# A change to a kernel

A Trainium2 kernel in Tile for eight cores. Each change is traced through the code before it is run; then its result is given, and at the end why.

## The inputs

From the reference program:

~~~python
D_MODEL = 2048
BATCH = 1
SEQ = 256
DEPTH = 2
EPS = 1e-6
MLA_HEADS = 8
MLA_Q_RANK = 512
MLA_KV_RANK = 256
MLA_NOPE = 128
MLA_ROPE = 64
MLA_V = 128
MLA_OUT = MLA_HEADS * MLA_V
ROPE_BASE = 10000.0
Q_BLOCK = 128
SSD_HEADS = 8
SSD_HEAD_DIM = 64
SSD_GROUPS = 2
SSD_STATE = 128
SSD_CONV = 4
SSD_CHUNK = 128
SSD_INNER = SSD_HEADS * SSD_HEAD_DIM
SSD_CONV_DIM = SSD_INNER + 2 * SSD_GROUPS * SSD_STATE
GLA_HEADS = 4
GLA_HEAD_K = 64
GLA_HEAD_V = 128
GLA_GATE_RANK = 16
GLA_GATE_TAU = 16.0
GLA_CHUNK = 64
GLA_KD = GLA_HEADS * GLA_HEAD_K
GLA_VD = GLA_HEADS * GLA_HEAD_V
D_FF = 5632
FFN_CONV = 3
D_MIX = MLA_OUT + SSD_INNER + GLA_VD
IN_SIZES = (MLA_Q_RANK, MLA_KV_RANK, MLA_ROPE,
            SSD_INNER, SSD_CONV_DIM, SSD_HEADS,
            GLA_KD, GLA_KD, GLA_VD, GLA_GATE_RANK, GLA_VD)
D_IN = MLA_Q_RANK + MLA_KV_RANK + MLA_ROPE + SSD_INNER + SSD_CONV_DIM + SSD_HEADS + 2 * GLA_KD + 2 * GLA_VD + GLA_GATE_RANK
~~~

The reference program's inputs, by name, type and shape, before any split over the cores:

~~~text
x: bfloat16 [1, 256, 2048]
attn_norm: bfloat16 [2, 2048]
w_in: bfloat16 [2, 2048, 3928]
mla_q_norm: bfloat16 [2, 512]
mla_w_uq: bfloat16 [2, 512, 1536]
mla_kv_norm: bfloat16 [2, 256]
mla_w_ukv: bfloat16 [2, 256, 2048]
ssd_conv_w: bfloat16 [2, 4, 1024]
ssd_conv_b: bfloat16 [2, 1024]
ssd_dt_bias: bfloat16 [2, 8]
ssd_a_log: bfloat16 [2, 8]
ssd_d: bfloat16 [2, 8]
ssd_norm: bfloat16 [2, 512]
gla_w_gk: bfloat16 [2, 16, 256]
gla_b_gk: bfloat16 [2, 256]
gla_norm: bfloat16 [2, 128]
w_out: bfloat16 [2, 2048, 2048]
ffn_norm: bfloat16 [2, 2048]
ffn_w_gate: bfloat16 [2, 2048, 5632]
ffn_w_up: bfloat16 [2, 2048, 5632]
ffn_dw_w: bfloat16 [2, 3, 5632]
ffn_dw_b: bfloat16 [2, 5632]
ffn_w_down: bfloat16 [2, 5632, 2048]
final_norm: bfloat16 [2048]
~~~

## The kernel

This version passes the check below.

~~~python
import numpy as np
import concourse.bass as bass
from concourse import mybir
BF = mybir.dt.bfloat16
F32 = mybir.dt.float32
H = mybir.dt.float16
ACTF = mybir.ActivationFunctionType
ALU = mybir.AluOpType
AXL = mybir.AxisListType
AX = ("core_a", "core_b", "hbm")
G8 = [list(range(8))]
NEG = -1.0e30
def input_shard_spec():
    return {
        "x": (None, None, AX),
        "attn_norm": (None, AX),
        "ffn_norm": (None, AX),
        "final_norm": (AX,),
        "mla_w_uq": (None, None, AX),
        "mla_w_ukv": (None, None, AX),
        "w_out": (None, None, AX),
        "ffn_w_gate": (None, None, AX),
        "ffn_w_up": (None, None, AX),
        "ffn_dw_w": (None, None, AX),
        "ffn_dw_b": (None, AX),
        "ffn_w_down": (None, AX, None),
    }
def _consts():
    import ml_dtypes
    p = np.arange(128)
    ident = np.eye(128, dtype=np.float32)
    fi = np.zeros((128, 128), np.float32)
    for i in range(128):
        fi[i, i % 64] = 1.0
        fi[i, 64 + i % 64] = 1.0
    mlaneg = np.where(p[None, :] <= p[:, None], 0.0, NEG).astype(np.float32)
    m01 = (p[:, None] <= p[None, :]).astype(np.float32)
    selrot = np.zeros((128, 128), np.float32)
    for i in range(64):
        selrot[40 + i, i] = 1.0
        if i < 32:
            selrot[40 + 32 + i, 64 + i] = -1.0
        else:
            selrot[40 + i - 32, 64 + i] = 1.0
    mn = np.where(m01 > 0, 0.0, NEG).astype(np.float32)
    MN = np.concatenate([mn, np.zeros((128, 128), np.float32), mn], axis=1)
    ca = np.concatenate([ident, np.ones((128, 256), np.float32)], axis=1)
    cb = np.concatenate([fi, mlaneg, m01, selrot, MN], axis=1)
    inv = 10000.0 ** (-np.arange(0, 64, 2, dtype=np.float32) / np.float32(64))
    ang = np.arange(256, dtype=np.float32)[:, None] * inv[None, :].astype(np.float32)
    cos, sin = np.cos(ang).T, np.sin(ang).T
    rope = np.concatenate([cos, cos, sin, sin], axis=0).astype(np.float32)
    mm = np.zeros((8, 128, 2), np.float32)
    for r in range(8):
        for q in range(104):
            c = 104 * r + q
            if c < 512:
                mm[r, q, 0] = 1.0
            elif c < 768:
                mm[r, q, 1] = 1.0
    return [t.astype(ml_dtypes.bfloat16) for t in (ca, cb, mm)] + [rope]
def kernel(tc, ins, outs):
    nc = tc.nc
    can, cbn, mmn, ropen = _consts()
    ca_d = nc.inline_tensor(can, name="cst_a")
    cb_d = nc.inline_tensor(cbn, name="cst_b")
    mm_d = nc.inline_tensor(mmn, name="cst_m")
    rp_d = nc.inline_tensor(ropen, name="cst_r")
    V, S, P, T, SP = nc.vector, nc.scalar, nc.gpsimd, nc.tensor, nc.sync
    pid = nc.partition_id()
    NOSYNC = mybir.DependencyInfo(mybir.DependencyClass.NoSync, mybir.DependencyReason.DATA)
    from contextlib import ExitStack
    with ExitStack() as es:
        cpool = es.enter_context(tc.sbuf_pool(name="cpool", bufs=1))
        wpool = es.enter_context(tc.sbuf_pool(name="wpool", bufs=1))
        rpool = es.enter_context(tc.sbuf_pool(name="rpool", bufs=1))
        kp = es.enter_context(tc.sbuf_pool(name="work", bufs=1))
        psp = es.enter_context(tc.psum_pool(name="ps", bufs=1))
        BIG = {"grow": "bigA", "YC": "bigA", "DS0": "bigA", "ob0": "bigA", "DS1": "bigB", "ob1": "bigB", "garg": "bigB"}
        def wk(shape, dt, name, bufs=1):
            return kp.tile(shape, dt, name=name, tag=BIG.get(name, name), bufs=bufs)
        def ps(name, dt=F32, tag="b"):
            w = 512 if dt == F32 else 1024
            return psp.tile([128, w], dt, name=name, tag=tag, bufs=6 if tag == "b" else 2)
        def mm(out, lhsT, rhs, start, stop):
            return T.matmul(out, lhsT=lhsT, rhs=rhs, start=start, stop=stop, skip_group_check=True)
        def after(b, a):
            tc.add_manual_dep(b.ins, a.ins.name, NOSYNC, reason="psum bank start order")
        act = S.activation
        xl = wk([128, 2, 256], BF, "xl")
        SP.dma_start(xl[:], ins["x"][0].rearrange("(t p) c -> p t c", p=128))
        CA = cpool.tile([128, can.shape[1]], BF, name="CA")
        S.dma_start(CA[:], ca_d[:, :])
        identb = CA[:, 0:128]
        onesb = CA[:, 128:384]
        ga0 = cpool.tile([128, 2], BF, name="ga0")
        S.dma_start(ga0[:], ins["attn_norm"][0, :].rearrange("(j p) -> p j", p=128), allow_slow_non_contiguous=True)
        PR = wk([27, 704], BF, "PR")
        wgk = cpool.tile([128, 2, 128], BF, name="wgk")
        grow = wk([1, 2, 832], BF, "grow")
        uqt = cpool.tile([128, 5, 256], BF, name="uqt")
        kvt = cpool.tile([128, 4, 256], BF, name="kvt")
        identh_t = cpool.tile([128, 128], H, name="identh")
        identh = identh_t[:]
        onesh_t = cpool.tile([128, 128], H, name="onesh")
        onesh = onesh_t[:]
        onesf_t = cpool.tile([128, 128], F32, name="onesf")
        onesf = onesf_t[:]
        cols = cpool.tile([128, 4], F32, name="cols")
        c16, qsc, mhalf = cols[:, 0:1], cols[:, 1:2], cols[:, 2:3]
        half4 = cpool.tile([128, 4], F32, name="half4")
        PRM = cpool.tile([128, 6, 27], F32, name="PRM")
        CB = cpool.tile([128, cbn.shape[1]], BF, name="CB")
        FI = CB[:, 0:128]
        mlaneg = CB[:, 128:256]
        m01 = CB[:, 256:384]
        selrot = CB[:, 384:512]
        MN = CB[:, 512:896]
        RP = cpool.tile([128, 256], F32, name="RP")
        rope = RP[:]
        U = cpool.tile([128, 256], F32, name="U")
        mmask = cpool.tile([128, 2], BF, name="mmask")
        cbr = cpool.tile([1, 2, 128], BF, name="cbr")
        spr = cpool.tile([1, 3, 2], BF, name="spr")
        sp3 = cpool.tile([128, 3, 2], F32, name="sp3")
        gcol = cpool.tile([128, 2], F32, name="gcol")
        dgk = cpool.tile([128, 2, 4, 128], BF, name="dgk")
        dsk = cpool.tile([128, 2, 64], BF, name="dsk")
        Acol = cpool.tile([128, 2], F32, name="Acol")
        def params_memset():
            V.memset(PR[:], 0.0)
            V.memset(wgk[:], 0.0)
            V.memset(grow[0:1, :, 768:832], 1.0)
            V.memset(uqt[:, 4, :], 0.0)
            V.memset(kvt[:], 0.0)
            V.memset(cols[0:64, 0:1], 0.0625)
            V.memset(cols[64:128, 0:1], -0.0625)
            V.memset(cols[0:64, 1:2], 0.125)
            V.memset(cols[64:128, 1:2], 1.0)
            V.memset(half4[:], -0.5)
            V.memset(gcol[:], 1.0)
            V.memset(onesh, 1.0)
            V.memset(onesf, 1.0)
        def params_load():
            d = P.dma_start
            d(wgk[104:120, :, 0:64], ins["gla_w_gk"][:, :, bass.ds((pid // 2) * 64, 64)].rearrange("l k n -> k l n"), allow_slow_non_contiguous=True)
            d(wgk[104:120, :, 64:128], ins["gla_w_gk"][:, :, bass.ds((pid // 2) * 64, 64)].rearrange("l k n -> k l n"), allow_slow_non_contiguous=True)
            d(grow[0:1, :, 0:512], ins["mla_q_norm"][:, :].unsqueeze(0))
            d(grow[0:1, :, 512:768], ins["mla_kv_norm"][:, :].unsqueeze(0))
            for l in range(2):
                d(PR[13 + 4 * l:17 + 4 * l, 0:64], ins["ssd_conv_w"][l, :, bass.ds(pid * 64 + 512, 64)])
                d(PR[13 + 4 * l:17 + 4 * l, 64:128], ins["ssd_conv_w"][l, :, bass.ds(pid * 64, 64)])
            d(PR[23:25, 0:64], ins["gla_b_gk"][:, bass.ds((pid // 2) * 64, 64)])
            d(PR[23:25, 64:128], ins["gla_b_gk"][:, bass.ds((pid // 2) * 64, 64)])
            d(cbr[0:1, :, 0:64], ins["ssd_conv_b"][:, bass.ds(pid * 64 + 512, 64)].unsqueeze(0))
            d(cbr[0:1, :, 64:128], ins["ssd_conv_b"][:, bass.ds(pid * 64, 64)].unsqueeze(0))
            for i, nm in enumerate(["ssd_dt_bias", "ssd_a_log", "ssd_d"]):
                d(spr[0:1, i, :], ins[nm][:, bass.ds(pid, 1)].rearrange("l o -> (l o)").unsqueeze(0), allow_slow_non_contiguous=True)
            d(mmask[:], mm_d[bass.ds(pid, 1), :, :].rearrange("o p c -> p (o c)"))
            d(PR[21:23, 0:64], ins["gla_norm"][:, bass.ds((pid % 2) * 64, 64)])
            d(PR[21:23, 64:128], ins["ssd_norm"][:, bass.ds(pid * 64, 64)])
            d(PR[8:10, 0:256], ins["attn_norm"][:, :])
            d(PR[10:12, 0:256], ins["ffn_norm"][:, :])
            d(PR[12:13, 0:256], ins["final_norm"][:].unsqueeze(0))
            for l in range(2):
                d(PR[3 * l:3 * l + 3, :], ins["ffn_dw_w"][l, :, :])
            d(PR[6:8, :], ins["ffn_dw_b"][:, :])
            S.dma_start(CB[:], cb_d[:, :])
            S.dma_start(RP[:], rp_d[:, :])
        def params_compute():
            V.tensor_copy(identh, identb)
            ppr = ps("ppr", BF)
            for m in range(6):
                n = 128 if m < 5 else 64
                T.transpose(ppr[0:n, 28 * m:28 * m + 27], PR[0:27, 128 * m:128 * m + n], identb[0:27, 0:27])
                V.tensor_copy(PRM[0:n, m, :], ppr[0:n, 28 * m:28 * m + 27])
            psr = ps("psr", tag="s")
            mm(psr[:, 0:6], onesb[0:1, 0:128], spr[0:1, :, :].rearrange("o a b -> o (a b)"), True, True)
            V.tensor_copy(sp3[:].rearrange("p a b -> p (a b)"), psr[:, 0:6])
            pgc = ps("pgc", tag="s")
            tpid = T.partition_id()
            for l in range(2):
                mm(pgc[0:104, l:l + 1], grow[0:1, l, bass.ds(tpid * 104, 104)], onesb[0:1, 0:1], True, True)
            V.tensor_copy(gcol[0:104, :], pgc[0:104, 0:2])
            act(Acol[:], sp3[:, 1, :], ACTF.Exp)
            for l in range(2):
                for k in range(4):
                    V.tensor_scalar(dgk[:, l, k, :], identb, PRM[:, 0, 13 + 4 * l + k:14 + 4 * l + k], None, op0=ALU.mult)
                V.tensor_scalar(dsk[64:128, l, :], identb[64:128, 64:128], sp3[64:128, 2, l:l + 1], None, op0=ALU.mult)
            V.tensor_copy(U[:, 0:128], m01)
            V.memset(U[:, 128:256], 1.0)
        W = {}
        def load_win(l):
            w1 = wpool.tile([128, 2, 8, 512], BF, name="w1", tag="w1", bufs=1)
            w2 = wpool.tile([128, 2, 8, 129], BF, name="w2", tag="w2", bufs=1)
            wi = ins["w_in"]
            def seg(dst, c0, n, j, slow=False):
                SP.dma_start(dst, wi[l, :, c0:c0 + n].rearrange("(r j p) n -> j p r n", j=2, p=128)[j] if isinstance(c0, int)
                             else wi[l, :, bass.ds(c0, n)].rearrange("(r j p) n -> j p r n", j=2, p=128)[j], allow_slow_non_contiguous=slow)
            for j in range(2):
                seg(w1[:, j, :, 384:488], pid * 104, 104, j)
                seg(w1[:, j, :, 488:504], 3400, 16, j)
                seg(w1[:, j, :, 0:64], (pid // 2) * 64 + 2376, 64, j)
                seg(w1[:, j, :, 64:128], (pid // 2) * 64 + 2632, 64, j)
                seg(w1[:, j, :, 256:320], pid * 64 + 1856, 64, j)
                seg(w1[:, j, :, 320:384], pid * 64 + 1344, 64, j)
                seg(w2[:, j, :, 0:64], pid * 64 + 2888, 64, j)
                seg(w2[:, j, :, 64:128], (pid + 1 - (pid % 2) * 2) * 64 + 2888, 64, j)
                seg(w2[:, j, :, 128:129], pid + 2368, 1, j, slow=True)
                seg(w1[:, j, :, 128:192], pid * 64 + 3416, 64, j)
                seg(w1[:, j, :, 192:256], pid * 64 + 832, 64, j)
            return w1, w2
        def load_mla(l):
            uq, kv = uqt, kvt
            for h in range(2):
                SP.dma_start(uq[0:104, 2 * h:2 * h + 2, 0:192], ins["mla_w_uq"][l, 208 * h:208 * h + 208, :].rearrange("(s p) n -> p s n", p=104))
            SP.dma_start(uq[0:96, 4, 0:192], ins["mla_w_uq"][l, 416:512, :])
            SP.dma_start(kv[96:104, 0, :], ins["mla_w_ukv"][l, 0:8, :])
            SP.dma_start(kv[0:104, 1:3, :], ins["mla_w_ukv"][l, 8:216, :].rearrange("(s p) n -> p s n", p=104))
            SP.dma_start(kv[0:40, 3, :], ins["mla_w_ukv"][l, 216:256, :])
            P.tensor_scalar(uq[0:104, :, 192:224], uq[0:104, :, 160:192], -1.0, None, op0=ALU.mult)
            P.tensor_copy(uq[0:104, :, 224:256], uq[0:104, :, 128:160])
            return uq, kv
        def load_wout(l):
            wo = wpool.tile([128, 16, 256], BF, name="wo", tag="wo", bufs=1)
            src = ins["w_out"]
            for h in range(2):
                SP.dma_start(wo[0:64, 4 * h:4 * h + 4, :], src[l, 1536 + 256 * h:1792 + 256 * h, :].rearrange("(r p) n -> p r n", p=64))
                SP.dma_start(wo[64:128, 4 * h:4 * h + 4, :], src[l, 1024 + 256 * h:1280 + 256 * h, :].rearrange("(r p) n -> p r n", p=64))
            for h in range(4):
                SP.dma_start(wo[:, 8 + 2 * h:10 + 2 * h, :], src[l, 256 * h:256 * h + 256, :].rearrange("(r p) n -> p r n", p=128))
            return wo
        def load_gu(l):
            gu = [wpool.tile([128, 4, 1408], BF, name="gu%d" % q, tag="gu%d" % q, bufs=1) for q in range(4)]
            for j in range(2):
                for r in range(8):
                    k0 = 256 * r + 128 * j
                    gt = gu[j * 2 + r // 4]
                    for h in range(2):
                        SP.dma_start(gt[:, r % 4, 352 * h:352 * h + 352], ins["ffn_w_gate"][l, k0:k0 + 128, 352 * h:352 * h + 352])
                    for h in range(2):
                        SP.dma_start(gt[:, r % 4, 768 + 320 * h:1088 + 320 * h], ins["ffn_w_up"][l, k0:k0 + 128, 320 * h:320 * h + 320])
                    if r % 4 == 3:
                        h = r // 4
                        SP.dma_start(gt[:, :, 704:768], ins["ffn_w_up"][l, 1024 * h:1024 * h + 1024, 640:704].rearrange("(r j p) n -> j p r n", j=2, p=128)[j])
            return gu
        def load_down(l):
            wd = [wpool.tile([128, 2048], BF, name="wd%d" % m, tag="wd%d" % m, bufs=1) for m in range(6)]
            for m in range(6):
                n = 128 if m < 5 else 64
                for h in range(4):
                    SP.dma_start(wd[m][0:n, 512 * h:512 * h + 512], ins["ffn_w_down"][l, 128 * m:128 * m + n, 512 * h:512 * h + 512])
            return wd
        X0 = [rpool.tile([128, 8, 256], H, name="X0%d" % j) for j in range(2)]
        X1 = [rpool.tile([128, 8, 256], H, name="X1%d" % j) for j in range(2)]
        SS0 = rpool.tile([128, 8, 4], F32, name="SS0")
        SS1 = rpool.tile([128, 8, 4], F32, name="SS1")
        MR = rpool.tile([128, 8, 256], H, name="MR")
        SSM = rpool.tile([128, 8, 4], F32, name="SSM")
        BC = rpool.tile([128, 8, 256], H, name="BC")
        YB = rpool.tile([128, 8, 256], H, name="YB")
        YA = rpool.tile([128, 8, 256], H, name="YA")
        SSY = rpool.tile([128, 8, 2], F32, name="SSY")
        DR = [YA, YB]
        recv = X0 + X1 + [SS0, SS1, MR, SSM, BC, YB, YA, SSY]
        NS = 40
        cc = es.enter_context(tc.collective(replica_groups=G8, shared_outs=[t[:] for t in recv], sems=NS))
        sems = list(cc.sems)
        def ag(out, in_, pat="R p f -> S p R f", how="repeat"):
            sem = sems.pop(0)
            inc = cc.remote_dma_broadcast_einops(out, in_, remote_sem=sem, **{how: pat})
            cc.wait_inc(sem, 16, acquire=[out])
        def send_x(Xb, j, xcol, gcl):
            xp = wk([128, 256], H, "xp%d" % j)
            V.tensor_scalar(xp[:], xcol, gcl, None, op0=ALU.mult)
            ag(Xb[j][:], xp[:])
            sq = wk([128, 256], BF, "sq%d" % j)
            act(sq[:], xcol, ACTF.Square)
            pss = ps("pss", tag="s")
            for t in range(2):
                mm(pss[:, t:t + 1], sq[:, 128 * t:128 * t + 128], onesb[:, 0:1], True, True)
            return pss
        def send_ss(SSb, pss_list):
            ssl = wk([128, 4], F32, "ssl")
            for j in range(2):
                V.tensor_copy(ssl[:, 2 * j:2 * j + 2], pss_list[j][:, 0:2])
            ag(SSb[:], ssl[:])
        def rstd(dst, src, scale, name):
            n = src.shape[-1]
            ve = wk([128, 4], F32, "ve" + name)
            V.tensor_scalar(ve[:, 0:n], src, scale, 1e-6, op0=ALU.mult, op1=ALU.add)
            P.tensor_tensor(dst, ve[:, 0:n], half4[:, 0:n], op=ALU.pow)
        def bcast_tok(rs, cols=(0, 1), tag="s"):
            dg = wk([128, 2, 128], H, "dg")
            for t in range(2):
                V.tensor_scalar(dg[:, t, :], identh, rs[:, cols[t]:cols[t] + 1], None, op0=ALU.mult)
            pb = ps("pb", tag=tag)
            mm(pb[:, 0:256], onesh, dg[:].rearrange("p a b -> p (a b)"), True, True)
            return pb
        def bcast_sb(rs, name, cols=(0, 1), dt=F32):
            pb = bcast_tok(rs, cols)
            rb = wk([128, 256], dt, name)
            act(rb[:], pb[:, 0:256], ACTF.Copy)
            return rb
        def rs_from(SSb, nm):
            ss = wk([128, 2], F32, "ss" + nm)
            V.tensor_reduce(ss[:], SSb[:].rearrange("p r (j t) -> p t r j", j=2), axis=AXL.XY, op=ALU.add)
            rs = wk([128, 2], F32, "rs" + nm)
            rstd(rs[:], ss[:], 1.0 / 2048, nm)
            return rs
        w1, w2 = load_win(0)
        xc = [None, None]
        pxs = [ps("px", BF) for j in range(2)]
        for j in range(2):
            for t in range(2):
                T.transpose(pxs[j][:, 128 * t:128 * t + 128], xl[:, t, 128 * j:128 * j + 128], identb)
        ga0f = wk([128, 2], F32, "ga0f")
        V.tensor_copy(ga0f[:], ga0[:])
        pss = [send_x(X0, j, pxs[j][:, 0:256], ga0f[:, j:j + 1]) for j in range(2)]
        send_ss(SS0, pss)
        for j in range(2):
            xc[j] = wk([128, 256], F32, "xa%d" % j)
            V.tensor_copy(xc[j][:], pxs[j][:, 0:256])
        params_memset()
        params_load()
        uq, kv = load_mla(0)
        wo = load_wout(0)
        gu = load_gu(0)
        wd = load_down(0)
        u2 = wk([128, 260], H, "u2")
        V.memset(u2[:], 0.0)
        zw = wk([128, 128], H, "zw")
        V.memset(zw[:], 0.0)
        gts = [wk([128, 260], H, "gt%d" % i) for i in range(2)]
        for g in gts:
            V.memset(g[:], 0.0)
        adt = wk([128, 4], F32, "adt")
        V.memset(adt[:], 0.0)
        for l in range(2):
            P3, P0, P2, PV, P1 = [ps("P%d" % i) for i in range(5)]
            def fm(Pt, c0, j, n=128):
                for r in range(8):
                    mm(Pt[0:n, 0:256], w1[:, j, r, c0:c0 + n], X0[j][:, r, :], j == 0 and r == 0, j == 1 and r == 7)
            def tmv(j):
                for t in range(2):
                    for r in range(8):
                        st = j == 0 and r == 0 and t == 0
                        k = mm(PV[:, 129 * t:129 * t + 129], X0[j][:, r, 128 * t:128 * t + 128], w2[:, j, r, :], st, j == 1 and r == 7)
                        if st:
                            tmv.first = k
                        if j == 0 and r == 0 and t == 1:
                            after(k, tmv.first)
            fm(P3, 384, 0, 120)
            fm(P0, 0, 0)
            fm(P2, 256, 0)
            tmv(0)
            fm(P1, 128, 0)
            if l == 0:
                params_compute()
            fm(P3, 384, 1, 120)
            sq3 = wk([128, 256], BF, "sq3")
            act(sq3[0:104, :], P3[0:104, 0:256], ACTF.Square)
            rs = rs_from(SS0, "a")
            fm(P0, 0, 1)
            rb = bcast_sb(rs, "rba")
            t3 = wk([128, 256], H, "t3")
            V.scalar_tensor_tensor(t3[0:120, :], P3[0:120, 0:256], gcol[0:120, l:l + 1], rb[0:120, :], op0=ALU.mult, op1=ALU.mult)
            ag(MR[0:104], t3[0:104, :])
            fm(P2, 256, 1)
            pg = ps("pg")
            mm(pg[:, 0:256], wgk[0:120, l, :], t3[0:120, :], True, True)
            pm = ps("pm", tag="s")
            for t in range(2):
                mm(pm[:, 2 * t:2 * t + 2], sq3[0:104, 128 * t:128 * t + 128], mmask[0:104, :], True, True)
            ssm = wk([128, 4], F32, "ssm")
            for t in range(2):
                V.tensor_scalar(ssm[:, 2 * t:2 * t + 2], pm[:, 2 * t:2 * t + 2], rs[:, t:t + 1], rs[:, t:t + 1], op0=ALU.mult, op1=ALU.mult)
            ag(SSM[:], ssm[:])
            V.tensor_tensor(u2[:, 3:259], P2[:, 0:256], rb[:], op=ALU.mult)
            tmv(1)
            pc = ps("pc")
            mm(pc[:, 0:256], cbr[0:1, l, :], onesb[0:1, 0:256], True, False)
            for k in range(4):
                mm(pc[:, 0:256], dgk[:, l, k, :], u2[:, k:k + 256], False, k == 3)
            bcx = wk([128, 256], H, "bcx")
            act(bcx[:], pc[:, 0:256], ACTF.Silu)
            ag(BC[0:64], bcx[0:64, :])
            fm(P1, 128, 1)
            gax = wk([128, 256], F32, "gax")
            gmn = wk([128, 256], F32, "gmn")
            act(gax[:], pg[:, 0:256], ACTF.Abs, bias=PRM[:, 0, 23 + l:24 + l])
            V.tensor_scalar(gmn[:], pg[:, 0:256], PRM[:, 0, 23 + l:24 + l], 0.0, op0=ALU.add, op1=ALU.min)
            dtx = wk([128, 2], F32, "dtx")
            for t in range(2):
                V.tensor_scalar(dtx[:, t:t + 1], PV[:, 129 * t + 128:129 * t + 129], rs[:, t:t + 1], sp3[:, 0, l:l + 1], op0=ALU.mult, op1=ALU.add)
            dax = wk([128, 2], F32, "dax")
            V.scalar_tensor_tensor(dax[:], dtx[:], -1.0, dtx[:], op0=ALU.mult, op1=ALU.max)
            qk = wk([128, 256], H, "qk")
            V.scalar_tensor_tensor(qk[:], P0[:, 0:256], qsc, rb[:], op0=ALU.mult, op1=ALU.mult)
            vt = wk([128, 2, 128], H, "vt")
            for t in range(2):
                act(vt[:, t, :], PV[:, 129 * t:129 * t + 128], ACTF.Copy, scale=rs[:, t:t + 1])
            rz = wk([128, 256], F32, "rz")
            V.tensor_tensor(rz[:], P1[:, 0:256], rb[:], op=ALU.mult)
            srz = wk([128, 256], H, "srz")
            act(srz[:], rz[:], ACTF.Silu)
            act(gax[:], gax[:], ACTF.Exp, scale=-1.0)
            act(dax[:], dax[:], ACTF.Exp, scale=-1.0)
            act(gax[:], gax[:], ACTF.Ln, bias=1.0)
            act(dax[:], dax[:], ACTF.Ln, bias=1.0)
            rm = wk([128, 4], F32, "rm")
            sm4 = wk([128, 4], F32, "sm4")
            V.tensor_reduce(sm4[:], SSM[:].rearrange("p r c -> p c r"), axis=AXL.X, op=ALU.add)
            for t in range(2):
                V.tensor_scalar(sm4[:, 2 * t:2 * t + 1], sm4[:, 2 * t:2 * t + 1], 0.5, None, op0=ALU.mult)
            rstd(rm[:], sm4[:], 1.0 / 256, "m")
            pq = ps("pq")
            for s in range(5):
                mm(pq[:, 0:256], uq[0:104, s, 0:128], MR[0:104, s, :], s == 0, s == 4)
            pq2 = ps("pq2")
            for s in range(5):
                mm(pq2[:, 0:256], uq[0:104, s, 128:256], MR[0:104, s, :], s == 0, s == 4)
            pk2 = ps("pk2")
            mm(pk2[:, 0:256], selrot[0:104, :], MR[0:104, 7, :], True, True)
            pk = ps("pk")
            for s in range(4):
                mm(pk[:, 0:256], kv[0:104, s, 0:128], MR[0:104, 4 + s, :], s == 0, s == 3)
            qn = wk([128, 256], H, "qn")
            act(qn[:], pq[:, 0:256], ACTF.Copy)
            gsc = wk([128, 256], F32, "gsc")
            V.tensor_tensor_scan(gsc[:], gmn[:], gax[:], 0.0, op0=ALU.add, op1=ALU.subtract)
            sg = wk([128, 256], F32, "sg")
            V.tensor_scalar(sg[:], gsc[:], c16, None, op0=ALU.mult)
            garg = wk([128, 4, 256], F32, "garg")
            V.tensor_scalar(garg[:, 0, :], sg[:], sg[:, 127:128], None, op0=ALU.subtract)
            for i, (n, w) in enumerate([(2, 128), (4, 64), (8, 32)]):
                sgv = sg[:].rearrange("p (c w) -> p c w", w=w)
                V.tensor_tensor(garg[:, 1 + i, :].rearrange("p (c w) -> p c w", w=w), sgv, sgv[:, :, w // 2 - 1:w // 2].to_broadcast([128, n, w]), op=ALU.subtract)
            V.tensor_scalar(garg[:, 0:3, :], garg[:, 0:3, :], 0.0, None, op0=ALU.min)
            V.tensor_scalar(garg[:, 3, :], garg[:, 3, :], 40.0, None, op0=ALU.min)
            ge = wk([128, 4, 256], BF, "ge")
            act(ge[:], garg[:], ACTF.Exp)
            tk = wk([128, 256], H, "tk")
            V.tensor_tensor(tk[:], pk2[:, 0:256], rope, op=ALU.mult)
            tq = wk([128, 256], H, "tq")
            V.tensor_tensor(tq[:], pq2[:, 0:256], rope, op=ALU.mult)
            rkb = bcast_sb(rm, "rkb", cols=(1, 3))
            pf = ps("pf")
            mm(pf[:, 0:256], FI, tk[:], True, True)
            kd = wk([128, 256], H, "kd")
            act(kd[:], pf[:, 0:256], ACTF.Copy)
            kn = wk([128, 256], H, "kn")
            V.tensor_tensor(kn[:], pk[:, 0:256], rkb[:], op=ALU.mult)
            rqc = wk([128, 4], F32, "rqc")
            V.tensor_scalar(rqc[:], rm[:], float(192 ** -0.5), None, op0=ALU.mult)
            vm = wk([128, 2, 128], H, "vm")
            for t in range(2):
                pv = ps("pv")
                for s in range(4):
                    mm(pv[:, 0:128], MR[0:104, 4 + s, 128 * t:128 * t + 128], kv[0:104, s, 128:256], s == 0, s == 3)
                act(vm[:, t, :], pv[:, 0:128], ACTF.Copy, scale=rm[:, 2 * t + 1:2 * t + 2])
            pT = wk([128, 3, 128], H, "pT")
            mx = wk([128, 2], F32, "mx")
            nb = wk([128, 2], F32, "nb")
            sme = wk([128, 2], F32, "sme")
            rcp = wk([128, 2], F32, "rcp")
            ppl, dql = [], []
            psqs = []
            for t in range(2):
                n = 128 * (t + 1)
                psq = ps("psq")
                mm(psq[:, 0:n], qn[:, 128 * t:128 * t + 128], kn[:, 0:n], True, False)
                mm(psq[:, 0:n], tq[:, 128 * t:128 * t + 128], kd[:, 0:n], False, False)
                mm(psq[:, n - 128:n], identb, mlaneg, False, True)
                psqs.append(psq)
            for t in range(2):
                n = 128 * (t + 1)
                psq = psqs[t]
                V.tensor_reduce(mx[:, t:t + 1], psq[:, 0:n], axis=AXL.X, op=ALU.max)
                V.tensor_scalar(nb[:, t:t + 1], mx[:, t:t + 1], rqc[:, 2 * t:2 * t + 1], -1.0, op0=ALU.mult, op1=ALU.mult)
                pp = wk([128, 256], H, "pp%d" % t)
                act(pp[:, 0:n], psq[:, 0:n], ACTF.Exp, bias=nb[:, t:t + 1], scale=rqc[:, 2 * t:2 * t + 1], accum_out=sme[:, t:t + 1])
                ppl.append(pp)
            gq = wk([128, 4, 256], BF, "gq")
            gk = wk([128, 4, 256], BF, "gk")
            V.tensor_tensor(gk[0:64], ge[64:128], qk[64:128, :].unsqueeze(1).to_broadcast([64, 4, 256]), op=ALU.mult)
            V.tensor_tensor(gq[0:64], ge[0:64], qk[0:64, :].unsqueeze(1).to_broadcast([64, 4, 256]), op=ALU.mult)
            for t in range(2):
                V.reciprocal(rcp[:, t:t + 1], sme[:, t:t + 1])
                dq = wk([128, 128], H, "dq%d" % t)
                V.tensor_scalar(dq[:], identh, rcp[:, t:t + 1], None, op0=ALU.mult)
                dql.append(dq)
            ptp = ps("ptp")
            for t in range(2):
                mm(ptp[:, 128 * t:128 * t + 128], ppl[t][:, 0:128], dql[t][:], True, True)
                if t == 1:
                    mm(ptp[:, 256:384], ppl[t][:, 128:256], dql[t][:], True, True)
            act(pT[:].rearrange("p a b -> p (a b)"), ptp[:, 0:384], ACTF.Copy)
            ps1 = ps("ps1")
            mm(ps1[:, 0:128], gk[0:64, 0, 0:128], gq[0:64, 0, 128:256], True, True)
            psd = ps("psd")
            mm(psd[:, 0:256], zw[0:64, :], gq[0:64, 0, :], True, False)
            for c in range(2):
                b = 128 * c
                mm(psd[0:64, b + 64:b + 128], gk[0:64, 1, b:b + 64], gq[0:64, 1, b + 64:b + 128], False, False)
            for c in range(2):
                for h in range(2):
                    b = 128 * c + 64 * h
                    mm(psd[64 * h:64 * h + 32, b + 32:b + 64], gk[0:64, 2, b:b + 32], gq[0:64, 2, b + 32:b + 64], False, False)
            for c in range(2):
                for h in range(4):
                    b = 128 * c + 32 * h
                    mm(psd[32 * h:32 * h + 32, b:b + 32], gk[0:64, 3, b:b + 32], gq[0:64, 3, b:b + 32], False, c == 1 and h == 3)
            po2 = ps("po2")
            mm(po2[:, 0:256], vm[:, 0, :], pT[:, 0:2, :].rearrange("p a b -> p (a b)"), True, False)
            mm(po2[:, 128:256], vm[:, 1, :], pT[:, 2, :], False, True)
            Y1 = wk([128, 256], H, "Y1")
            act(Y1[:], po2[:, 0:256], ACTF.Copy)
            ag(YA[:], Y1[:])
            at = wk([128, 3, 128], H, "at")
            act(at[:, 1, :], ps1[:, 0:128], ACTF.Copy)
            for c in range(2):
                V.tensor_tensor(at[:, 2 * c, :], psd[:, 128 * c:128 * c + 128], m01, op=ALU.mult)
            dt = wk([128, 2], F32, "dt")
            V.scalar_tensor_tensor(dt[:], dtx[:], 0.0, dax[:], op0=ALU.max, op1=ALU.add)
            V.tensor_scalar(adt[:, 0:2], dt[:], Acol[:, l:l + 1], -1.0, op0=ALU.mult, op1=ALU.mult)
            V.tensor_copy(adt[:, 3:4], adt[:, 0:1])
            abc = wk([128, 2, 128], F32, "abc")
            for t in range(2):
                V.tensor_scalar(abc[:, t, :], onesf, adt[:, t:t + 1], None, op0=ALU.mult)
            po = ps("po")
            mm(po[:, 0:256], vt[:, 0, :], at[:, 0:2, :].rearrange("p a b -> p (a b)"), True, False)
            mm(po[:, 128:256], vt[:, 1, :], at[:, 2, :], False, True)
            pac = ps("pac", tag="s")
            mm(pac[:, 0:2], U[:, 0:128], adt[:, 0:2], True, False)
            mm(pac[:, 0:2], onesf, adt[:, 2:4], False, True)
            pa = ps("pa")
            mm(pa[:, 0:256], abc[:, 0, :], U[:], True, False)
            mm(pa[:, 128:256], abc[:, 1, :], U[:, 0:128], False, True)
            acol = wk([128, 2], F32, "acol")
            V.tensor_copy(acol[:], pac[:, 0:2])
            darg = wk([128, 384], F32, "darg")
            V.scalar_tensor_tensor(darg[:, 0:256], pa[:, 0:256], acol[:, 0:1], MN[:, 0:256], op0=ALU.subtract, op1=ALU.add)
            V.scalar_tensor_tensor(darg[:, 256:384], pa[:, 128:256], acol[:, 1:2], MN[:, 256:384], op0=ALU.subtract, op1=ALU.add)
            dec = wk([128, 384], H, "dec")
            act(dec[:], darg[:], ACTF.Exp)
            gsq = wk([128, 256], BF, "gsq")
            act(gsq[:], po[:, 0:256], ACTF.Square)
            pxx = ps("pxx", H)
            xdt = wk([128, 2, 64], H, "xdt")
            for t in range(2):
                T.transpose(pxx[:, 64 * t:64 * t + 64], bcx[64:128, 128 * t:128 * t + 128], identh[64:128, 64:128])
            for t in range(2):
                V.tensor_scalar(xdt[:, t, :], pxx[:, 64 * t:64 * t + 64], dt[:, t:t + 1], None, op0=ALU.mult)
            pn = ps("pn", tag="s")
            for t in range(2):
                mm(pn[:, t:t + 1], gsq[:, 128 * t:128 * t + 128], onesb[:, 0:1], True, True)
            gr2 = wk([128, 2], F32, "gr2")
            rstd(gr2[:], pn[:, 0:2], 1.0 / 128, "g")
            gs = wk([128, 256], H, "gs")
            V.tensor_scalar(gs[0:64, :], srz[0:64, :], PRM[0:64, 0, 21 + l:22 + l], None, op0=ALU.mult)
            gy = wk([128, 256], F32, "gy")
            V.tensor_tensor(gy[0:64, :], po[0:64, 0:256], gs[0:64, :], op=ALU.mult)
            psc = ps("psc")
            goff = T.partition_id() // 4 * 2
            for i in range(2):
                mm(psc[:, 0:256], BC[0:64, bass.ds(goff + i, 1), 0:128].rearrange("p a f -> p (a f)"),
                   BC[0:64, bass.ds(goff + 4 + i, 1), :].rearrange("p a f -> p (a f)"), i == 0, False)
            for i in range(2):
                mm(psc[:, 256:384], BC[0:64, bass.ds(goff + i, 1), 128:256].rearrange("p a f -> p (a f)"),
                   BC[0:64, bass.ds(goff + 4 + i, 1), 128:256].rearrange("p a f -> p (a f)"), False, i == 1)
            sT = wk([128, 384], BF, "sT")
            V.tensor_tensor(sT[:], psc[:, 0:384], dec[:], op=ALU.mult)
            py = ps("py")
            mm(py[64:128, 0:256], xdt[:, 0, :], sT[:, 0:256], True, False)
            mm(py[64:128, 0:256], dsk[64:128, l, :], bcx[64:128, :], False, False)
            mm(py[64:128, 128:256], xdt[:, 1, :], sT[:, 256:384], False, True)
            Y2 = wk([128, 256], H, "Y2")
            pb = bcast_tok(gr2)
            V.tensor_tensor(Y2[0:64, :], gy[0:64, :], pb[0:64, 0:256], op=ALU.mult)
            y2 = wk([128, 256], F32, "y2")
            V.tensor_tensor(y2[64:128, :], py[64:128, 0:256], srz[64:128, :], op=ALU.mult)
            V.tensor_scalar(Y2[64:128, :], y2[64:128, :], PRM[64:128, 0, 21 + l:22 + l], 2.0 ** -9, op0=ALU.mult, op1=ALU.mult)
            ag(YB[:], Y2[:])
            ysq = wk([128, 256], BF, "ysq")
            act(ysq[64:128, :], y2[64:128, :], ACTF.Square)
            pys = ps("pys", tag="s")
            for t in range(2):
                mm(pys[:, t:t + 1], ysq[64:128, 128 * t:128 * t + 128], onesb[64:128, 0:1], True, True)
            ssy = wk([128, 2], F32, "ssy")
            V.tensor_copy(ssy[:], pys[:, 0:2])
            ag(SSY[:], ssy[:])
            pw = [ps("pw%d" % j) for j in range(2)]
            for j in range(2):
                for r in range(8):
                    mm(pw[j][:, 0:256], wo[:, 8 + r, 128 * j:128 * j + 128], YA[:, r, :], r == 0, False)
            sy = wk([128, 2], F32, "sy")
            V.tensor_reduce(sy[:], SSY[:].rearrange("p r t -> p t r"), axis=AXL.X, op=ALU.add)
            ry = wk([128, 2], F32, "ry")
            rstd(ry[:], sy[:], 1.0 / 512, "y")
            ryb = bcast_tok(ry)
            ryh = wk([128, 256], BF, "ryh")
            V.tensor_scalar(ryh[64:128, :], ryb[64:128, 0:256], 512.0, None, op0=ALU.mult)
            for h in range(2):
                V.tensor_tensor(YB[64:128, 4 * h:4 * h + 4, :], YB[64:128, 4 * h:4 * h + 4, :], ryh[64:128, :].unsqueeze(1).to_broadcast([64, 4, 256]), op=ALU.mult)
            x1 = [None, None]
            pss = []
            for j in range(2):
                for r in range(8):
                    mm(pw[j][:, 0:256], wo[:, r, 128 * j:128 * j + 128], YB[:, r, :], False, r == 7)
                x1[j] = wk([128, 256], F32, "xb%d" % j)
                V.tensor_tensor(x1[j][:], pw[j][:, 0:256], xc[j][:], op=ALU.add)
                pss.append(send_x(X1, j, x1[j][:], PRM[:, j, 10 + l:11 + l]))
            send_ss(SS1, pss)
            if l == 0:
                w1n, w2n = load_win(1)
                uqn, kvn = load_mla(1)
                won = load_wout(1)
            PG = [ps("pgu%d" % m) for m in range(6)]
            first = {}
            def ffn_mm(m, j):
                if m < 5:
                    for gi in range(2):
                        for r in range(8):
                            st = j == 0 and r == 0 and gi == 0
                            k = mm(PG[m][:, 256 * gi:256 * gi + 256], gu[j * 2 + r // 4][:, r % 4, 768 * gi + 128 * m:768 * gi + 128 * m + 128], X1[j][:, r, :], st, j == 1 and r == 7)
                            if st:
                                first[m] = k
                            if j == 0 and r == 0 and gi == 1:
                                after(k, first[m])
                else:
                    for r in range(8):
                        mm(PG[m][:, 0:256], gu[j * 2 + r // 4][:, r % 4, 640:768], X1[j][:, r, :], j == 0 and r == 0, j == 1 and r == 7)
            acts = [None] * 6
            for m in range(6):
                ffn_mm(m, 0)
            rs1 = rs_from(SS1, "b")
            rb1 = None
            for i, m in enumerate([5, 0, 1, 2, 3, 4]):
                ffn_mm(m, 1)
                if i == 0:
                    rb1 = bcast_sb(rs1, "rbb")
                    rb1h = wk([128, 256], H, "rb1h")
                    V.tensor_copy(rb1h[:], rb1[:])
                n = 128 if m < 5 else 64
                gt = gts[i % 2]
                V.tensor_tensor(gt[0:n, 2:258], PG[m][0:n, 0:256], rb1[0:n, :], op=ALU.mult)
                c0 = wk([128, 256], F32, "fc0", 2)
                act(c0[0:n, :], gt[0:n, 2:258], ACTF.Identity, bias=PRM[0:n, m, 6 + l:7 + l], scale=PRM[0:n, m, 3 * l + 2:3 * l + 3])
                V.scalar_tensor_tensor(c0[0:n, :], gt[0:n, 1:257], PRM[0:n, m, 3 * l + 1:3 * l + 2], c0[0:n, :], op0=ALU.mult, op1=ALU.add)
                V.scalar_tensor_tensor(c0[0:n, :], gt[0:n, 0:256], PRM[0:n, m, 3 * l:3 * l + 1], c0[0:n, :], op0=ALU.mult, op1=ALU.add)
                fs = wk([128, 256], H, "fs", 2)
                act(fs[0:n, :], c0[0:n, :], ACTF.Silu)
                V.tensor_tensor(fs[0:n, :], fs[0:n, :], rb1h[0:n, :], op=ALU.mult)
                a = wk([128, 256], H, "fa%d" % m)
                up = PG[m][:, 256:512] if m < 5 else PG[m][64:128, 0:256]
                V.tensor_tensor(a[0:n, :], up, fs[0:n, :], op=ALU.mult)
                acts[m] = a
            DS = [wk([128, 8, 256], H, "DS%d" % j) for j in range(2)]
            x2 = [None, None]
            pss = []
            def gnext(j):
                return PRM[:, j, 9:10] if l == 0 else PRM[:, j, 12:13]
            MO = [5, 0, 1, 2, 3, 4]
            def down_mm(pd, j, i, ms, last=None):
                for h in range(2):
                    c = 2 * (2 * i + h) + j
                    for m in ms:
                        n = 128 if m < 5 else 64
                        k = mm(pd[:, 256 * h:256 * h + 256], wd[m][0:n, 128 * c:128 * c + 128], acts[m][0:n, :], m == 5 and h == 0, m == 4)
                        if m == 5 and h == 1:
                            after(k, last)
                        last = k
                return last
            for j in range(2):
                pds = {}
                if j == 0:
                    for i in range(4):
                        pds[i] = ps("pd")
                        down_mm(pds[i], j, i, MO[:5])
                for i in range(4):
                    if j == 0:
                        pd = pds[i]
                        down_mm(pd, j, i, MO[5:])
                    else:
                        pd = ps("pd")
                        down_mm(pd, j, i, MO)
                    dst = DS[j][:, 2 * i:2 * i + 2, :].rearrange("p a b -> p (a b)")
                    if i % 2 == 0:
                        act(dst, pd[:], ACTF.Copy)
                    else:
                        V.tensor_copy(dst, pd[:])
                ag(DR[j][:], DS[j][:], pat="R p S f -> S p R f", how="rearrange")
            if l == 0:
                gun = load_gu(1)
                wdn = load_down(1)
            for j in range(2):
                pu = ps("pu", tag="s")
                for r in range(8):
                    mm(pu[:, 0:256], identh, DR[j][:, r, :], r == 0, r == 7)
                x2[j] = wk([128, 256], F32, "xa%d" % j)
                V.tensor_tensor(x2[j][:], pu[:, 0:256], x1[j][:], op=ALU.add)
                pss.append(send_x(X0, j, x2[j][:], gnext(j)))
            send_ss(SS0, pss)
            xc = x2
            if l == 0:
                w1, w2, uq, kv, wo, gu, wd = w1n, w2n, uqn, kvn, won, gun, wdn
        rsf = rs_from(SS0, "a")
        for t in range(2):
            ob = wk([128, 2048], BF, "ob%d" % t)
            for h in range(2):
                pt = ps("pt", H)
                for r in range(4):
                    for j in range(2):
                        T.transpose(pt[:, 256 * r + 128 * j:256 * r + 128 * j + 128], X0[j][:, 4 * h + r, 128 * t:128 * t + 128], identh)
                dst = ob[:, 1024 * h:1024 * h + 1024]
                if h == 0:
                    act(dst, pt[:], ACTF.Copy, scale=rsf[:, t:t + 1])
                else:
                    V.tensor_scalar(dst, pt[:], rsf[:, t:t + 1], None, op0=ALU.mult)
                SP.dma_start(outs[0][0, 128 * t:128 * t + 128, 1024 * h:1024 * h + 1024], dst)
~~~

## The check

Each version is built for the chip and then run in the instruction-level simulator with its race detector on. The run must end, and the outputs must be finite and agree with the reference within bounds. A version can fail by a data race, a semaphore race, a deadlock, NaN or inf, wrong values, a read of memory that it has not written, or a refusal by the build. The simulator fills memory that was never written with NaN and refuses most reads of bytes that still belong to an earlier tile. Tile gives a tile its slot at its first write; tiles of one tag take their slots in the order in which the code first writes them, while other ready work may be reordered; a deadlock over slots is found when the kernel is built. The race detector takes semaphore waits and drains, with what follows from them, as order. Queue order serves between TensorE's matmuls and transposes, except in the row-tile case below; on another engine it does not order a compute instruction's write after an earlier compute instruction's read, whatever the distance. It also counts as data races, when nothing orders them, two engines on one PSUM bank and 32-partition quadrant, reads included; two matmuls from different row tiles of one tiling mode into one bank and quadrant; and two Pool instructions in which different Q7 cores both read or both write the same 16 partitions, the cores being counted from each operand's start partition. A wait on an engine's compute instruction covers its earlier compute instructions. Most reads of SBUF or PSUM bytes last written under another tensor's name are refused, padding included.

## Change 1, to the kernel above

~~~diff
--- before.py
+++ after.py
@@ -77,6 +77,7 @@
         kp = es.enter_context(tc.sbuf_pool(name="work", bufs=1))
         psp = es.enter_context(tc.psum_pool(name="ps", bufs=1))
         BIG = {"grow": "bigA", "YC": "bigA", "DS0": "bigA", "ob0": "bigA", "DS1": "bigB", "ob1": "bigB", "garg": "bigB"}
+        es.enter_context(tc.manual_schedule())
         def wk(shape, dt, name, bufs=1):
             return kp.tile(shape, dt, name=name, tag=BIG.get(name, name), bufs=bufs)
         def ps(name, dt=F32, tag="b"):
@@ -141,12 +142,14 @@
             V.memset(gcol[:], 1.0)
             V.memset(onesh, 1.0)
             V.memset(onesf, 1.0)
-        def params_load():
+        def params_load0():
             d = P.dma_start
             d(wgk[104:120, :, 0:64], ins["gla_w_gk"][:, :, bass.ds((pid // 2) * 64, 64)].rearrange("l k n -> k l n"), allow_slow_non_contiguous=True)
             d(wgk[104:120, :, 64:128], ins["gla_w_gk"][:, :, bass.ds((pid // 2) * 64, 64)].rearrange("l k n -> k l n"), allow_slow_non_contiguous=True)
             d(grow[0:1, :, 0:512], ins["mla_q_norm"][:, :].unsqueeze(0))
             d(grow[0:1, :, 512:768], ins["mla_kv_norm"][:, :].unsqueeze(0))
+        def params_load():
+            d = P.dma_start
             for l in range(2):
                 d(PR[13 + 4 * l:17 + 4 * l, 0:64], ins["ssd_conv_w"][l, :, bass.ds(pid * 64 + 512, 64)])
                 d(PR[13 + 4 * l:17 + 4 * l, 64:128], ins["ssd_conv_w"][l, :, bass.ds(pid * 64, 64)])
@@ -218,8 +221,6 @@
             SP.dma_start(kv[96:104, 0, :], ins["mla_w_ukv"][l, 0:8, :])
             SP.dma_start(kv[0:104, 1:3, :], ins["mla_w_ukv"][l, 8:216, :].rearrange("(s p) n -> p s n", p=104))
             SP.dma_start(kv[0:40, 3, :], ins["mla_w_ukv"][l, 216:256, :])
-            P.tensor_scalar(uq[0:104, :, 192:224], uq[0:104, :, 160:192], -1.0, None, op0=ALU.mult)
-            P.tensor_copy(uq[0:104, :, 224:256], uq[0:104, :, 128:160])
             return uq, kv
         def load_wout(l):
             wo = wpool.tile([128, 16, 256], BF, name="wo", tag="wo", bufs=1)
@@ -308,6 +309,8 @@
             rs = wk([128, 2], F32, "rs" + nm)
             rstd(rs[:], ss[:], 1.0 / 2048, nm)
             return rs
+        params_memset()
+        params_load0()
         w1, w2 = load_win(0)
         xc = [None, None]
         pxs = [ps("px", BF) for j in range(2)]
@@ -321,7 +324,6 @@
         for j in range(2):
             xc[j] = wk([128, 256], F32, "xa%d" % j)
             V.tensor_copy(xc[j][:], pxs[j][:, 0:256])
-        params_memset()
         params_load()
         uq, kv = load_mla(0)
         wo = load_wout(0)
@@ -377,6 +379,8 @@
                 V.tensor_scalar(ssm[:, 2 * t:2 * t + 2], pm[:, 2 * t:2 * t + 2], rs[:, t:t + 1], rs[:, t:t + 1], op0=ALU.mult, op1=ALU.mult)
             ag(SSM[:], ssm[:])
             V.tensor_tensor(u2[:, 3:259], P2[:, 0:256], rb[:], op=ALU.mult)
+            V.tensor_scalar(uq[0:104, :, 192:224], uq[0:104, :, 160:192], -1.0, None, op0=ALU.mult)
+            V.tensor_copy(uq[0:104, :, 224:256], uq[0:104, :, 128:160])
             tmv(1)
             pc = ps("pc")
             mm(pc[:, 0:256], cbr[0:1, l, :], onesb[0:1, 0:256], True, False)
~~~

### Trace

1. Hunks, in order.
- `es.enter_context(tc.manual_schedule())` is entered after the pools. It bears on the order of all instructions and on tags "b" (6 banks), "s" (2) and every `wk` tag.
- `params_load` is split. `params_load0` takes the `wgk` and `grow` DMAs.
- `load_mla` loses two Pool ops on `uq` columns 192:256.
- `params_memset()` and `params_load0()` move before `load_win(0)`. The old memset call goes.
- Two Vector ops on `uq[0:104, :, 192:256]` join the layer loop after the `u2` write.

2. Manual schedule. The body of `manual_schedule` is not printed; the name suggests written order per engine. The printed lines can show whether written order is feasible. An instruction there can hang if it needs a slot whose last accessor is written later, so each tag is walked.

3. Tag "b", layer start. `px` twice takes 2. `fm(P3)`, `fm(P0)`, `fm(P2)` and `tmv(0)` take the other 4. P1 is the seventh. Are both `px` read by then? Their last reads, `V.tensor_copy(xc[j][:], pxs[j][:, 0:256])`, are written before the loop. `ppr` then makes six live with P0–P3 and PV, and is read inside `params_compute`. `pg` comes next: five P tiles plus `pg` is 6. `pc` follows `t3`, the last P3 read, and `u2`, the last P2 read. No wait points forward.

4. Tag "b", middle. Before `pq`, the lines `gmn`, `dtx`, `qk`, `vt`, `rz` and `bcx` finish pg, PV, P0, P1 and pc. Then pq, pq2, pk2 and pk make 4, and `pf` makes at most 5 with `qn` already written. Two `pv`, then two `psq`, then ptp, ps1, psd and po2 are each read before a sixth excess tile. po, pa, pxx, psc and py follow the `at` and Y1 reads. `pw` takes 2. The six PG tiles need all banks: both `pw` are read by `x1` first. Four `pd` follow the last `up` read. In layer 1 the start finds every `pd` already copied to DS. Closed.

5. Tag "s", at the tail: pu0, pss0, pu1, pss1, where pss0 lives until `send_ss`. pu0 is read by `x2[0]`, freeing its slot for pu1; `x2[1]` frees it for pss1. Two slots suffice from a free pool. The earlier pair pss0 and pss1 follows `ryh`, the last `ryb` read.

6. Single-slot SBUF tags. bigA holds `grow`, read by the `pgc` matmuls in layer 0, then DS0 and ob0. bigB goes garg, DS1, garg, DS1, ob1, each read before the next write. `xa0` is read by `x1` before `x2` rewrites it. w1 and wo are reloaded after their last matmuls; gu and wd after all `down_mm`.

7. Could written order hang across cores? In `ag` each core sends before `cc.wait_inc(sem, 16, acquire=[out])`, and all cores run the same sequence, so the earliest unfinished exchange always has its sends issued. Semaphores: 3 + 2 × 14 = 31, within 40. The engine of those waits is not printed.

8. Can a peer overwrite a shared buffer early? YA as DR[0] is written only after the peer has X1 from this core, which follows this core's `pw` reads of YA. Layer-1 Y1 into YA needs both X0 halves, which follow both `pu` sums. X0, MR, BC and SSM reads feed Y1 or Y2 and thus the later sends. These are data chains, independent of schedule.

9. Early memsets. Do the DMAs still follow? `V.memset(wgk[:], 0.0)` precedes the `wgk` loads. `V.memset(grow[0:1, :, 768:832], 1.0)` is disjoint from 0:768. PR, `kvt` and `uqt[:, 4, :]` are cleared before their loads. `half4` is set before any `rstd`. Nothing in the memsets reads a late input.

10. New `uq` ops. Who writes 128:192 on rows 0:104? Segments 0–3 come whole from DMA; segment 4 has rows 0:96 from DMA and 96:104 from the memset. Results fill 192:256 before the `pq2` matmul, which is written later. Engine legality: bf16 in SBUF, one input, immediate scalar, start partition 0, disjoint columns. For layer 1, `uqn` is the same tile, reloaded after the layer-0 reads, and the loop repeats the ops, so rotation columns are fresh. Tile tracks these dependencies, including the DMA semaphore. Vector merely waits for SP DMAs that need no later Vector work.

11. Names: `d` is defined in both functions; all tiles exist before the early calls. The `after` edges point from earlier to later matmuls, matching written order, so a start still clears its bank before the second half writes.

12. Forecast: no fault found, so a pass. The riskiest new access is the Vector read of `uq[0:104, :, 160:192]`, closed by the memset of segment 4 and the loads in `load_mla`. The remaining risk is the unseen body of `manual_schedule`, with a slot deadlock the likeliest form.

Verdict before the run: it passes the check (chance of passing: 80 in 100).

### Result

The version was refused by the build.

~~~text
ValueError: add_manual_dep: a NoSync edge I-423 (traced at kernel.py:100) -> I-415 (traced at kernel.py:100) (reason: psum bank start order) is not allowed inside a manual_schedule() region
~~~

## Trying a fix

The build refuses a NoSync edge from I-423 to I-415 because it lies inside a `manual_schedule()` region. Both numbers belong to matmuls traced through `mm`, and the edge is made by `after`. The numbers differ by eight: in `tmv(0)`, t == 0 issues eight matmuls into PV, the first with start set, and the ninth opens t == 1 and calls `after(k, tmv.first)`. That is the first such call in traced order. The added line `es.enter_context(tc.manual_schedule())` encloses it. Step 11 checked only the edges' direction. `ffn_mm` and `down_mm` hold the same slip. This repair gives the start order without edges. The clearing matmul is already written first on TensorE at all three places, so the calls and their helper go while the manual schedule stays.

~~~diff
--- before.py
+++ after.py
@@ -69,5 +69,4 @@
     V, S, P, T, SP = nc.vector, nc.scalar, nc.gpsimd, nc.tensor, nc.sync
     pid = nc.partition_id()
-    NOSYNC = mybir.DependencyInfo(mybir.DependencyClass.NoSync, mybir.DependencyReason.DATA)
     from contextlib import ExitStack
     with ExitStack() as es:
@@ -86,6 +85,4 @@
         def mm(out, lhsT, rhs, start, stop):
             return T.matmul(out, lhsT=lhsT, rhs=rhs, start=start, stop=stop, skip_group_check=True)
-        def after(b, a):
-            tc.add_manual_dep(b.ins, a.ins.name, NOSYNC, reason="psum bank start order")
         act = S.activation
         xl = wk([128, 2, 256], BF, "xl")
@@ -348,9 +345,5 @@
                     for r in range(8):
                         st = j == 0 and r == 0 and t == 0
-                        k = mm(PV[:, 129 * t:129 * t + 129], X0[j][:, r, 128 * t:128 * t + 128], w2[:, j, r, :], st, j == 1 and r == 7)
-                        if st:
-                            tmv.first = k
-                        if j == 0 and r == 0 and t == 1:
-                            after(k, tmv.first)
+                        mm(PV[:, 129 * t:129 * t + 129], X0[j][:, r, 128 * t:128 * t + 128], w2[:, j, r, :], st, j == 1 and r == 7)
             fm(P3, 384, 0, 120)
             fm(P0, 0, 0)
@@ -622,5 +615,4 @@
                 won = load_wout(1)
             PG = [ps("pgu%d" % m) for m in range(6)]
-            first = {}
             def ffn_mm(m, j):
                 if m < 5:
@@ -628,9 +620,5 @@
                         for r in range(8):
                             st = j == 0 and r == 0 and gi == 0
-                            k = mm(PG[m][:, 256 * gi:256 * gi + 256], gu[j * 2 + r // 4][:, r % 4, 768 * gi + 128 * m:768 * gi + 128 * m + 128], X1[j][:, r, :], st, j == 1 and r == 7)
-                            if st:
-                                first[m] = k
-                            if j == 0 and r == 0 and gi == 1:
-                                after(k, first[m])
+                            mm(PG[m][:, 256 * gi:256 * gi + 256], gu[j * 2 + r // 4][:, r % 4, 768 * gi + 128 * m:768 * gi + 128 * m + 128], X1[j][:, r, :], st, j == 1 and r == 7)
                 else:
                     for r in range(8):
@@ -667,14 +655,10 @@
                 return PRM[:, j, 9:10] if l == 0 else PRM[:, j, 12:13]
             MO = [5, 0, 1, 2, 3, 4]
-            def down_mm(pd, j, i, ms, last=None):
+            def down_mm(pd, j, i, ms):
                 for h in range(2):
                     c = 2 * (2 * i + h) + j
                     for m in ms:
                         n = 128 if m < 5 else 64
-                        k = mm(pd[:, 256 * h:256 * h + 256], wd[m][0:n, 128 * c:128 * c + 128], acts[m][0:n, :], m == 5 and h == 0, m == 4)
-                        if m == 5 and h == 1:
-                            after(k, last)
-                        last = k
-                return last
+                        mm(pd[:, 256 * h:256 * h + 256], wd[m][0:n, 128 * c:128 * c + 128], acts[m][0:n, :], m == 5 and h == 0, m == 4)
             for j in range(2):
                 pds = {}
~~~

No manual edge remains, so this refusal cannot recur. In each shared bank the matmul with start set is written before the other half's first one, and TensorE queue order then keeps the bits right, provided the region keeps written order, as its name makes likely. No tile, slot or semaphore count changes. The remaining risk is a second refusal or a slot deadlock that the first message hid, since the build stopped at that refusal. Chance of passing: 77 in 100.

The patched version passed the check.

The pass confirms that the refused calls were the only thing in the way; no run tested the three places apart, and the patched version was not run on a chip. The patch cures the fault and gives up nothing of change 1. That written order replaces the edges is read from the region's name.

## Why change 1 failed

The rule that decides the case comes from the builder's message: a NoSync edge between two instructions of a `manual_schedule()` region entered, as here, without `engines=` is not admitted. Before change 1 the kernel was outside such a region, so the edges could stand; by the reason they carry, "psum bank start order", they were meant to keep a starting matmul ahead of the first matmul of the other half of its bank.

The Trainium skill's PSUM page shows why that order matters: a matmul with `first_mm` clears the written-bits of the whole bank in its quadrants, so a start placed after the second half's first write would lose that partial sum. The same page says that matmuls start and complete in program order.

On a chip. The build refuses this version, so no program exists and nothing reaches a chip.

The trace in hindsight. Step 11 went wrong: "The `after` edges point from earlier to later matmuls, matching written order". It asked whether the edges agreed with the new order and never whether the region admits them. It also gave their direction backwards in the builder's terms: `after` passes the later matmul first, and the message prints that one in front of the arrow.

Step 1 listed the region as bearing on "the order of all instructions". The call in `after` is the kernel's only `add_manual_dep`, so it was the first line to set against that region: an edge that steers the scheduler has no work where written order is kept. Step 12 named a slot deadlock as the likeliest remaining risk instead.

Step 7 also needs a correction. It treated `cc.wait_inc` as a wait on some unprinted engine. By default it executes nothing and holds no engine; later accesses of the `acquire=` buffers on this core wait for the count. Its recount, 3 + 2 × 14 = 31 of 40 semaphores, is right. The slot walks of steps 3 to 6 agree with the patched version, which keeps the order of those lines and passed.

To carry over. When a change puts a kernel under `tc.manual_schedule()` without `engines=`, so that every engine is ordered, look for every `add_manual_dep` call in the region: a NoSync edge there is refused. If one is dropped, check that written order already issues each starting matmul before the other matmuls of its bank.
